# A change to a kernel

A Trainium2 kernel in raw Bass. Each change is traced through the code before it is run; then its result is given, and at the end why.

## The inputs

From the reference program:

~~~python
D_MODEL = 1024
BATCH = 1
SEQ = 512
DEPTH = 1
N_META = 16
BLOCK = 128
WINDOW = 128
PAD_FRONT = BLOCK - N_META
ATTN_HEADS = 8
ATTN_KV_HEADS = 2
HEAD_DIM = 64
ROPE_THETA = 10000.0
ATTN_Q_W = ATTN_HEADS * HEAD_DIM
ATTN_KV_W = ATTN_KV_HEADS * HEAD_DIM
GLA_HEADS = 4
GLA_KEY_DIM = 64
GLA_VAL_DIM = 128
GLA_K_W = GLA_HEADS * GLA_KEY_DIM
GLA_V_W = GLA_HEADS * GLA_VAL_DIM
GLA_GATE_RANK = 16
GLA_GATE_NORM = 16.0
GLA_CHUNK = 64
N_GROUPS = 4
EXPERTS_PER_GROUP = 8
EXPERT_TOP_K = 2
EXPERT_FF = 256
NORM_EPS = 1e-6
MASK_VALUE = -1e30
IN_WIDTHS = (ATTN_Q_W, ATTN_KV_W, ATTN_KV_W,
             GLA_K_W, GLA_K_W, GLA_V_W, GLA_V_W,
             GLA_GATE_RANK,
             D_MODEL, D_MODEL)
IN_TOTAL = sum(IN_WIDTHS)
kernel_name = "hybrid_swa_sink_gla_hmoe_meta"
_drawn_inputs = setup_inputs
def setup_inputs(seed: int = 0) -> dict:
    key = jax.random.key(seed)
    ks = jax.random.split(key, 20)
    f32 = jnp.float32
    def nrm(k, shape, scale):
        return jax.random.normal(k, shape, f32) * scale
    L = DEPTH
    E = EXPERTS_PER_GROUP
    return {
        "x": nrm(ks[0], (BATCH, SEQ, D_MODEL), 1.0),
        "meta_tokens": nrm(ks[1], (N_META, D_MODEL), 1.0),
        "norm1_w": 1.0 + nrm(ks[2], (L, D_MODEL), 0.02),
        "w_in": nrm(ks[3], (L, D_MODEL, IN_TOTAL), D_MODEL ** -0.5),
        "q_norm_w": 1.0 + nrm(ks[4], (L, HEAD_DIM), 0.02),
        "k_norm_w": 1.0 + nrm(ks[5], (L, HEAD_DIM), 0.02),
        "attn_sinks": nrm(ks[6], (L, ATTN_HEADS), 0.5),
        "gla_gate_up": nrm(ks[7], (L, GLA_GATE_RANK, GLA_K_W), GLA_GATE_RANK ** -0.5),
        "gla_gate_bias": nrm(ks[8], (L, GLA_K_W), 0.02),
        "gla_norm_w": 1.0 + nrm(ks[9], (L, GLA_VAL_DIM), 0.02),
        "w_attn_branch": nrm(ks[10], (L, ATTN_Q_W, D_MODEL), ATTN_Q_W ** -0.5),
        "w_gla_branch": nrm(ks[11], (L, GLA_V_W, D_MODEL), GLA_V_W ** -0.5),
        "w_out": nrm(ks[12], (L, D_MODEL, D_MODEL), D_MODEL ** -0.5),
        "norm2_w": 1.0 + nrm(ks[13], (L, D_MODEL), 0.02),
        "router_group": nrm(ks[14], (L, D_MODEL, N_GROUPS), D_MODEL ** -0.5),
        "router_expert": nrm(ks[15], (L, N_GROUPS, D_MODEL, E), D_MODEL ** -0.5),
        "expert_w_gate": nrm(ks[16], (L, N_GROUPS, E, D_MODEL, EXPERT_FF), D_MODEL ** -0.5),
        "expert_w_up": nrm(ks[17], (L, N_GROUPS, E, D_MODEL, EXPERT_FF), D_MODEL ** -0.5),
        "expert_w_down": nrm(ks[18], (L, N_GROUPS, E, EXPERT_FF, D_MODEL), EXPERT_FF ** -0.5),
    }
def setup_inputs(seed=0):
    import zlib
    import numpy as np
    out = dict(_drawn_inputs(seed))
    spreads = {}
    factors = {'q_norm_w': 8.0,
     'k_norm_w': 7.59,
     'attn_sinks': 8.0,
     'gla_gate_bias': 7.129,
     'gla_norm_w': 3.216,
     'norm2_w': 2.89}
    for name, (base, spread) in spreads.items():
        noise = np.random.default_rng([zlib.crc32(name.encode()), seed]).standard_normal(out[name].shape)
        drawn = base * np.exp(spread * noise) if base else spread * noise
        out[name] = __import__('jax').numpy.asarray(drawn.astype(out[name].dtype))
    for name, factor in factors.items():
        out[name] = (out[name] * factor).astype(out[name].dtype)
    return out
~~~

## The kernel

This version passes the check below. Parts that the changes do not touch are left out, as marked.

~~~python
from contextlib import ExitStack
import numpy as np
import concourse.bass as bass
from concourse import mybir
F32 = mybir.dt.float32
F32R = mybir.dt.float32r
U32 = mybir.dt.uint32
I32 = mybir.dt.int32
ALU = mybir.AluOpType
ACT = mybir.ActivationFunctionType
AX = mybir.AxisListType
D = 1024
T = 512
P = 128
NB = T // P
KT = D // P
NM = 16
XC = NM + T
HQ, HKV, DH = 8, 2, 64
GH, GK, GV = 4, 64, 128
GC = 64
NCH = T // GC
RANK = 16
NG, EPG, FF = 4, 8, 256
NE = NG * EPG
EPS = 1e-6
SCALE = DH ** -0.5
NEG = -1e30
CW = 256
SLOT = 64
PAIRS = NE // 2
BODIES = PAIRS // 2
GU_BANK = (0, 1)
H_BANK = (2, 3)
DOWN_BANKS = ((4, 5), (6, 7))
ROWS_BANKS = (0, 1, 2, 3)
W_BANKS = (4, 7)
OH_BANK = (5, 6)
SCATTER_BANKS = (4, 7, 5, 6)
QA, KA, QG, KG, VG, RG, GD, GA, GG = 0, 512, 768, 1024, 1280, 1792, 2304, 2320, 3344
LOGITS = 2 * NG + NE
WO = 22
CST = {}
# ... lines 44 to 48 left out
NCST = _o
def shape_tables():
    c = np.zeros((P, NCST), np.float32)
    def put(name, value):
        a, b = CST[name]
        c[:value.shape[0], a:b] = value.reshape(value.shape[0], -1)
# ... lines 55 to 61 left out
    def angles(pos):
        a = pos.astype(np.float32)[..., None] * inv
        return (np.concatenate([np.cos(a), np.cos(a)], -1), np.concatenate([-np.sin(a), np.sin(a)], -1))
# ... lines 65 to 70 left out
    put("slots", np.tile(np.arange(1, SLOT + 1, dtype=np.float32), (P, 1)))
# ... lines 72 to 79 left out
    def __init__(self, tiles, full, free, families):
        self.tiles, self.full, self.free, self.families = tiles, full, free, families
        self.uses = [0] * len(tiles)
        self.turn = {f: 0 for f in families}
        self.where = {}
    def take(self, pe, family, name):
        ring = self.families[family]
        b = ring[self.turn[family] % len(ring)]
        self.turn[family] += 1
        if self.uses[b]:
            pe.wait_ge(self.free[b], self.uses[b])
        self.uses[b] += 1
        self.where[name] = (b, self.uses[b])
        return self.tiles[b]
    def done(self, name):
        return self.full[self.where[name][0]]
    def filled(self, name):
        b, n = self.where[name]
        return self.full[b], n
    def get(self, name):
        return self.tiles[self.where[name][0]]
    def read(self, name):
        return self.free[self.where[name][0]]
    def emptied(self, name):
        b, n = self.where[name]
        return self.free[b], n
def weight_chunks():
    out = [("gd", GD, RANK, KT), ("qg", QG, CW, KT), ("kg", KG, CW, KT), ("vg", VG, CW, KT), ("vg", VG + CW, CW, KT),
           ("kva", KA, CW, KT), ("qa", QA, CW, KT), ("qa", QA + CW, CW, KT), ("rg", RG, CW, KT), ("rg", RG + CW, CW, KT)]
    for q in range(4):
        out += [("ga", GA + q * CW, CW, KT), ("gg", GG + q * CW, CW, KT)]
    for half in range(2):
        out += [("wg", half * 512, 512, 4), ("wa", half * 512, 512, 4)]
    out += [("wo", q * CW, CW, KT) for q in range(4)]
    return out
CHUNKS = weight_chunks()
NCHUNK = len(CHUNKS)
EARLY_DMAS = 2
CONST_DMAS = 16
def split_buffer(c):
    return c % 2 if c < WO else (2, 3, 0, 1)[c - WO]
def last_unit(c):
    kind = CHUNKS[c][0]
    if kind in ("gd", "kg", "vg", "kva"):
        return ("unit", c, "m")
    return ("unit", c, 1 if kind in ("qg", "ga", "gg") else 3)
def schedule():
# ... lines 127 to 151 left out
    for b in range(NB):
        s += [("unit", 9, b)] + ([("glao", NB - 1)] if b == 0 else []) + [("qT", b), ("ognorm", b)]
    pairs = [(b, i) for b in range(NB) for i in range(4)]
    def product(n):
        b, i = pairs[n]
        return [("PV", b, i)] + ([("onorm", b)] if i == 3 else [])
    for c in range(10, 18):
        s += [("prep", c + 1)]
        for u in range(2):
            n = 2 * (c - 10) + u
            b, i = pairs[n]
            s += [("unit", c, u)] + (product(n - 2) if n >= 2 else [])
            s += [("S", b, i)] + ([("PT",) + pairs[n - 1]] if n >= 1 else [])
            if i == 2:
                s += [("ogT", b)] + ([("oT", b - 1)] if b >= 1 else [])
            s += [("sig", c, u)]
    s += [("prep", 19), ("unit", 18, 0)] + product(14) + [("PT",) + pairs[15], ("unit", 18, 1)] + product(15)
    s += [("unit", 18, 2), ("oT", NB - 1), ("unit", 18, 3)]
    s += [("prep", 20)] + [("unit", 19, u) for u in range(4)]
    s += [("prep", 21), ("unit", 20, 0), ("prep", 22), ("unit", 20, 1), ("unit", 20, 2), ("prep", 23), ("unit", 20, 3), ("hi", 24)]
    s += [("unit", 21, u) for u in range(4)] + [("lo", 24), ("hi", 25)]
    for n in range(4 * NB):
        s += [("unit", WO + n % 4, n // 4)] + ([("lo", 25)] if n == 0 else [])
        s += [("hT", n - 1)] if n >= 1 else []
        s += [("rstd", (n - 4) // 4)] if n >= 4 and n % 4 == 0 else []
        s += [("logit", n - 2)] if n >= 2 else []
        s += [("rank", (n - 8) // 4)] if n >= 8 and n % 4 == 0 else []
        s += [("route", (n - 5) // 4)] if n >= 5 and n % 4 == 1 else []
        s += [("weigh", (n - 6) // 4)] if n >= 6 and n % 4 == 2 else []
    s += [("hT", 15), ("rstd", 3), ("logit", 14), ("logit", 15), ("rank", 2), ("route", 3), ("rank", 3)]
    return s
SCHEDULE = schedule()
def layer_kernel(nc, x, meta_tokens, norm1_w, w_in, q_norm_w, k_norm_w, attn_sinks, gla_gate_up, gla_gate_bias,
                 gla_norm_w, w_attn_branch, w_gla_branch, w_out, norm2_w, router_rows, norm2_rows,
                 expert_w_gate, expert_w_up, expert_w_down, table, triangle, rows_hbm, out):
    with ExitStack() as ctx:
        def sb(name, shape, dt=F32):
            return ctx.enter_context(nc.sbuf_tensor(name, shape, dt))
        def sem(name):
            return ctx.enter_context(nc.semaphore(name))
# ... lines 192 to 207 left out
        def C(name, rows=P):
            a, b = CST[name]
            return cst[0:rows, a:b]
# ... lines 211 to 213 left out
        def at(name, offset, shape, dt=F32):
            size = int(np.prod(shape[1:])) * 4
            assert offset + size <= arena_size, (name, offset, size, arena_size)
            return nc.alloc_sbuf_tensor_at(name, shape, dt, offset=arena_start + offset)
# ... lines 218 to 223 left out
        G = 82 * K1
# ... lines 225 to 249 left out
        Q = G + 64 * K1 + 256
# ... lines 251 to 253 left out
        Y = Q + 8 * K1
# ... lines 255 to 264 left out
        def more(name, shape, dt=F32):
            t = at(name, place[0], shape, dt)
            place[0] += (int(np.prod(shape[1:])) * 4 + 31) // 32 * 32
            return t
# ... lines 269 to 290 left out
        WE = arena_size - 96 * K1
# ... lines 292 to 324 left out
        def view(t, rows, groups):
            return t[0:rows, 0:groups * DH].rearrange("p (g d) -> p g d", d=DH)
        tiles = [ctx.enter_context(nc.psum_tensor(f"bank{i}", [P, 512], F32)) for i in range(8)]
# ... lines 328 to 369 left out
        s_dve = sem("vector_chain")
# ... lines 371 to 387 left out
        def sem2(name):
            return [sem(f"{name}{i}") for i in range(2)]
        s_oh = sem2("onehot_built")
        s_tkm = sem2("row_numbers_multiplied")
        s_idx = sem2("row_numbers_ready")
        s_pw = sem("slot_weights_ready")
        s_seen = sem2("row_numbers_seen")
        s_xg = sem2("rows_gathered")
# ... lines 396 to 403 left out
        s_ohTm = sem2("onehot_transposed")
        s_ohT = sem2("onehotT_ready")
        s_down = sem2("down_done")
        s_yhi = sem2("y_hi_ready")
# ... lines 408 to 412 left out
        def w_source(c):
            kind, c0, n, kt = CHUNKS[c]
            if kind == "wa":
                return w_attn_branch[0, :, c0:c0 + n].rearrange("(k p) n -> p k n", p=P)
            if kind == "wg":
                return w_gla_branch[0, :, c0:c0 + n].rearrange("(k p) n -> p k n", p=P)
            if kind == "wo":
                return w_out[0, :, c0:c0 + n].rearrange("(k p) n -> p k n", p=P)
            return w_in[0, :, c0:c0 + n].rearrange("(p k) n -> p k n", k=KT)
        def w_view(t, c):
            kind, c0, n, kt = CHUNKS[c]
            return t[:, 0:kt * n].rearrange("p (k n) -> p k n", k=kt)
        def q_heads(b, g):
            return q_tok[:, b, :].rearrange("p (i g d) -> p g i d", g=2, d=DH)[:, g, :, :]
        def head_before(n, k):
            m = n - k
            return (m // 8, m % 8 // 2, m % 2)
        def chain(eng, s):
            count = [0]
            def link(ins):
                count[0] += 1
                ins.then_inc(s, 1)
                eng.wait_ge(s, count[0])
            return link
        def chunks_of(t):
            return t[:, :, :].rearrange("p j (c t) -> p (j c) t", t=GC)
# ... lines 439 to 456 left out
        def _(pe):
# ... lines 458 to 473 left out
            def cols(t, a, b):
                return lambda k: t[:, k, a:b]
            pe.wait_ge(s_early, EARLY_DMAS * 16)
            pe.wait_ge(s_ones, 1)
            for step in SCHEDULE:
# ... lines 479 to 492 left out
                elif kind == "unit":
                    _, c, u = step
                    name, c0, n, kt = CHUNKS[c]
                    if u == 0:
                        pe.wait_ge(s_lo, c + 1)
                    if c == 0 and u == 0:
                        for k in range(KT - 3, KT):
                            pe.wait_ge(*banks.emptied(("xT", k)))
# ... lines 501 to 503 left out
                    xa, xb = (0, NM) if meta else (NM, XC)
                    if name in ("qg", "gd", "ga", "gg") or name == "kg" and not meta:
                        ps = banks.take(pe, "unit", step)
                        a, b = (0, RANK) if name == "gd" else (u * P, (u + 1) * P)
# ... lines 508 to 513 left out
                    elif name in ("wa", "wg"):
                        if u == 0 and c0 == 0:
                            for b in range(NB):
                                pe.wait_ge(*banks.emptied(("ogT" if name == "wg" else "oT", b)))
# ... lines 518 to 521 left out
                    else:
                        ps = banks.take(pe, "unit", step)
                        last = mm3(ps[:, 0:n], cols(mhi, u * P, (u + 1) * P), cols(mlo, u * P, (u + 1) * P),
                                   cols(wh, 0, n), cols(wl, 0, n), KT, merged=(c0 == 0 and u == 0))
                    last.then_inc(banks.done(step), 1)
                elif kind == "z":
# ... lines 528 to 617 left out
                elif kind == "S":
                    _, b, i = step
                    if i == 0:
                        pe.wait_ge(*banks.emptied(("qT", b)))
                    if i == 0 and b == 0:
                        pe.wait_ge(*banks.emptied("kT"))
                        pe.wait_ge(*banks.emptied("kTm"))
# ... lines 625 to 676 left out
                    for j in range(2):
                        o = (c - WO) * CW + j * P
                        last = nc.tensor.transpose(ps[:, j * P:(j + 1) * P], h[:, b, o:o + P], ident)
                    last.then_inc(banks.done(step), 1)
                elif kind == "logit":
                    n = step[1]
                    b, q = n // 4, n % 4
                    if n == 0:
                        pe.wait_ge(s_router, 1)
                    pe.wait_ge(*banks.emptied(("hT", n)))
                    if q == 0:
                        logit_ps = banks.take(pe, "S", ("logits", b))
                    for k in (2 * q, 2 * q + 1):
                        last = nc.tensor.matmul(logit_ps[:, 0:LOGITS], xnT[b % 2][:, k, :], router[:, k, :],
                                                start=(k == 0), stop=(k == KT - 1))
                    if q == 3:
                        last.then_inc(banks.done(("logits", b)), 1)
                elif kind == "rank":
                    b = step[1]
                    pe.wait_ge(s_choice, b + 1)
                    if b == 0:
                        pe.wait_ge(s_tri, 1)
                        rank_ps = banks.take(pe, "O", "rank")
                    nc.tensor.matmul(rank_ps[:, b * NE:(b + 1) * NE], tri_r[:, :], chosen[:, b, :], start=(b == 0), stop=False)
                    later = NB - b
                    last = nc.tensor.matmul(rank_ps[:, (b + 1) * NE:(NB + 1) * NE].rearrange("p (a e) -> p a e", e=NE), ones[:, :],
                                            chosen[:, b:b + 1, :].to_broadcast([P, later, NE]), start=False, stop=(b == NB - 1))
                    if b == NB - 1:
                        last.then_inc(s_ranked, 1)
            def oh(s, b):
                return onehot[:, b, s * P:(s + 1) * P]
            def slot_matmul(s, j, a, z):
                for b in range(NB):
                    last = nc.tensor.matmul(tiles[W_BANKS[s]][:, a:z], oh(s, b), info[:, b, 2 * j + s, a:z],
                                            start=(b == 0), stop=(b == NB - 1))
                return last
            def onehot_transposes():
                for s in range(2):
                    for b in range(NB):
                        last = nc.tensor.transpose(tiles[OH_BANK[s]][:, b * P:(b + 1) * P], oh(s, b).bitcast(F32), ident)
                    last.then_inc(s_ohTm[s], 1)
            for s in range(2):
                pe.wait_ge(s_oh[s], 1)
                slot_matmul(s, 0, 0, 2).then_inc(s_tkm[s], 1)
            onehot_transposes()
            pe.wait_ge(s_rounds, 1)
            rounds = pe.value_load(rounds_i[0:1, 0:1], min_val=1, max_val=T // SLOT)
            with pe.Fori(0, rounds) as r:
                def slot_values(j):
                    for s in range(2):
                        pe.wait_ge(s_oh[s], r * BODIES + j + 1)
                        slot_matmul(s, j, 0, 6).then_inc(s_tkm[s], 1)
                def row_transposes(j):
                    for s in range(2):
                        pe.wait_ge(s_xg[s], 16 * (r * BODIES + j) + 16)
                        for half in range(2):
                            g = 2 * s + half
                            for k in range(4):
                                c = (4 * half + k) * P
                                last = nc.tensor.transpose(tiles[ROWS_BANKS[g]][:, k * P:(k + 1) * P], xg[:, s, c:c + P], ident)
                            last.then_inc(s_xt[g], 1)
                def expert_gate_up(i, s, f):
                    for k in range(KT):
                        for j in range(2):
                            last = nc.tensor.matmul(tiles[GU_BANK[s]][j * SLOT:(j + 1) * SLOT, f * FF:(f + 1) * FF],
                                                    xgT[:, k, s * P + j * SLOT:s * P + (j + 1) * SLOT], we[s][j][f][:, k, :],
                                                    start=(k == 0), stop=(k == KT - 1))
                    return last
                def hidden_transposes(s):
                    for f in range(2):
                        last = nc.tensor.transpose(tiles[H_BANK[s]][:, f * P:(f + 1) * P], hg[s][:, f * P:(f + 1) * P], ident)
                    last.then_inc(s_hTm[s], 1)
                def expert_down(s, half):
                    for f in range(2):
                        for j in range(2):
                            last = nc.tensor.matmul(tiles[DOWN_BANKS[s][half]][j * SLOT:(j + 1) * SLOT, :],
                                                    hT[s][:, f, j * SLOT:(j + 1) * SLOT],
                                                    we[s][j][2][:, f, half * 512:(half + 1) * 512],
                                                    start=(f == 0), stop=(f == 1))
                    return last
                pe.wait_ge(s_info, NB + 1)
                for s in range(2):
                    pe.wait_ge(s_idx[s], r * BODIES + 1)
                    last = slot_matmul(s, 0, 2, 6)
                last.then_inc(s_pwm, 1)
                row_transposes(0)
                pe.wait_ge(s_pw, r * BODIES + 1)
                slot_values(1)
                for s in range(2):
                    pe.wait_ge(s_ohT[s], r * BODIES + 1)
                onehot_transposes()
                for i in range(BODIES):
                    n = r * BODIES + i
                    pe.wait_ge(s_xgT[0], n + 1)
                    pe.wait_ge(s_xgT[1], n + 1)
                    pe.wait_ge(s_wgu[0], 64 * n + 64)
                    expert_gate_up(i, 0, 0)
                    expert_gate_up(i, 0, 1).then_inc(s_gu[0], 1)
                    pe.wait_ge(s_xgT[2], n + 1)
                    pe.wait_ge(s_xgT[3], n + 1)
                    pe.wait_ge(s_wgu[1], 64 * n + 64)
                    expert_gate_up(i, 1, 0)
                    for k in range(4):
                        pe.wait_ge(s_add[k], 2 * n + 1)
                    if i == 0:
                        pe.wait_ge(s_pw, n + 2)
                    if i + 2 < BODIES:
                        slot_values(i + 2)
                    pe.wait_ge(s_hg[0], n + 1)
                    hidden_transposes(0)
                    if i == 0:
                        for s in range(2):
                            pe.wait_ge(s_ohT[s], r * BODIES + 2)
                    if i + 2 < BODIES:
                        onehot_transposes()
                    expert_gate_up(i, 1, 1).then_inc(s_gu[1], 1)
                    if i + 2 < BODIES:
                        pe.wait_ge(s_pw, n + 3)
                        for s in range(2):
                            pe.wait_ge(s_ohT[s], r * BODIES + i + 3)
                    pe.wait_ge(s_hT[0], n + 1)
                    pe.wait_ge(s_wd[0], 32 * n + 32)
                    expert_down(0, 0)
                    pe.wait_ge(s_hg[1], n + 1)
                    hidden_transposes(1)
                    expert_down(0, 1).then_inc(s_down[0], 1)
                    pe.wait_ge(s_hT[1], n + 1)
                    pe.wait_ge(s_wd[1], 32 * n + 32)
                    expert_down(1, 0)
                    expert_down(1, 1).then_inc(s_down[1], 1)
                    if i + 1 < BODIES:
                        row_transposes(i + 1)
                    for s in range(2):
                        pe.wait_ge(s_ylo[s], n + 1)
                    for u in range(8):
                        b, half = u // 2, u % 2
                        if u >= 4:
                            pe.wait_ge(s_add[u % 4], 2 * n + 2)
                        cols_ = slice(half * 512, (half + 1) * 512)
                        for s in range(2):
                            for part in (y_hi, y_lo):
                                last = nc.tensor.matmul(tiles[SCATTER_BANKS[u % 4]][:, :], onehotT[i % 3][s][:, b, :],
                                                        part[s][:, cols_], start=(s == 0 and part is y_hi),
                                                        stop=(s == 1 and part is y_lo))
                        last.then_inc(s_sc[u % 4], 1)
                for s in range(2):
                    pe.wait_ge(s_oh[s], r * BODIES + BODIES + 1)
                    slot_matmul(s, 0, 0, 2).then_inc(s_tkm[s], 1)
                onehot_transposes()
        @block.sync
        def _(sp):
            def load_w(c):
                if c >= 2:
                    sp.wait_ge(s_lo, c - 1)
                sp.dma_start(w_view(wraw[c % 2], c), w_source(c)).then_inc(s_w[c % 2], 16)
# ... lines 832 to 842 left out
            def load(pair, s, gate_up, slots=(0, 1)):
                for j in slots:
                    e = pair * 2 + j
                    for i, w in ((0, expert_w_gate), (1, expert_w_up)) if gate_up else ((2, expert_w_down),):
                        src = w[0].rearrange("g e a n -> (g e) a n")[bass.ds(e, 1), :, :]
                        src = src.rearrange("o (p k) n -> p (o k) n", p=P) if gate_up else \
                            src.rearrange("o (k p) n -> p (o k) n", p=P)
                        sp.dma_start(we[s][j][i][:, :, :], src).then_inc((s_wgu if gate_up else s_wd)[s], 16)
            def reload(i, n):
                for s in range(2):
                    sp.wait_ge(s_gu[s], n)
                    load(2 * i + s, s, True)
                for s in range(2):
                    sp.wait_ge(s_down[s], n)
                    load(2 * i + s, s, False)
# ... lines 858 to 885 left out
        def _(act):
# ... lines 887 to 890 left out
            def squares(src, rows, width):
                if norms[0]:
                    act.wait_ge(s_mean2, norms[0])
                norms[0] += 1
                nc.scalar.activation(n_sq[0:rows, 0:width], src, ACT.Square).then_inc(s_square, 1)
            def exps(b):
                act.wait_ge(s_rdiff, b + 1)
                nc.scalar.activation(group[:, b, 3, :], logits[:, b, 0:NG], ACT.Exp, scale=b1[:, b, 5:6], bias=b1[:, b, 6:7],
                                     accum_out=b1[:, b, 8:9]).then_inc(s_rexp, 1)
                nc.scalar.activation(b1[:, b, 9:10], b1[:, b, 7:8], ACT.Exp, scale=b1[:, b, 5:6]).then_inc(s_rexp, 1)
            for step in SCHEDULE:
# ... lines 902 to 940 left out
                elif kind == "unit":
                    _, c, u = step
                    name, c0, n, kt = CHUNKS[c]
                    if name == "wa":
# ... lines 945 to 947 left out
                        continue
                    if name == "vg" and c == 4 or name == "qa" and c == 7 or name in ("wg", "wo"):
                        continue
                    if name in ("ga", "gg") and (c, u) == (10, 0):
                        act.wait_ge(*banks.filled(("glao", NB - 1)))
                    if (c, u) == (11, 0):
# ... lines 954 to 960 left out
                    elif name == "qg":
                        nc.scalar.activation(g_q[:, u, :], ps[:, :], ACT.Copy, scale=GK ** -0.5).then_inc(banks.read(step), 1)
                    elif name == "kg" and u != "m":
                        nc.scalar.activation(g_k[:, u, :], ps[:, :], ACT.Copy).then_inc(banks.read(step), 1)
                    elif name == "kg":
# ... lines 966 to 1040 left out
                    b = step[1]
                    act.wait_ge(*banks.filled(step))
                    dst, s = (ohi, s_ohi) if kind == "oT" else (oghi, s_oghi)
                    ps = banks.get(step)[:, :].rearrange("p (j t) -> p j t", j=4)
                    nc.scalar.activation(dst[:, :, b * P:(b + 1) * P], ps, ACT.Copy).then_inc(s, 1)
                elif kind == "hT":
                    n = step[1]
                    q, b = n % 4, n // 4
                    if n in (0, 3):
                        act.wait_ge(s_lo, WO + (3 if n == 0 else 4))
                    if q == 0 and b >= 2:
                        act.wait_ge(*banks.filled(("logits", b - 2)))
                    act.wait_ge(*banks.filled(step))
                    nc.scalar.activation(xnT[b % 2][:, 2 * q:2 * q + 2, :], banks.get(step)[:, 0:CW].rearrange("p (k t) -> p k t", k=2),
                                         ACT.Copy).then_inc(banks.read(step), 1)
                    if n >= 2:
                        act.wait_ge(s_sq2, n - 1)
                    nc.scalar.activation(square[n % 2][:, :], h[:, b, q * CW:(q + 1) * CW], ACT.Square,
                                         accum_out=b1[:, b, q:q + 1]).then_inc(s_sq2, 1)
                elif kind == "rstd":
                    b = step[1]
                    if b >= 2:
                        act.wait_ge(s_xsd[b - 2], 16)
                    act.wait_ge(s_r2, b + 1)
                    nc.scalar.activation(xs[b % 2][:, :].rearrange("p (k c) -> p c k", k=KT),
                                         h[:, b, :].rearrange("p (c k) -> p c k", k=KT), ACT.Copy,
                                         scale=b1[:, b, 5:6]).then_inc(s_xs_loc[b], 1)
                elif kind == "weigh":
                    exps(step[1])
            exps(NB - 1)
            act.wait_ge(s_rexp, 2 * NB)
            nc.scalar.activation(group[:, NB - 1, 3, 0:1], b1[:, NB - 1, 9:10], ACT.Silu)
            def onehot_out(j, m):
                for s in range(2):
                    act.wait_ge(s_ohTm[s], m + 1)
                    nc.scalar.activation(onehotT[j % 3][s][:, :, :].rearrange("p b t -> p (b t)"), tiles[OH_BANK[s]][:, :],
                                         ACT.Copy).then_inc(s_ohT[s], 1)
            def row_numbers(j, m):
                for s in range(2):
                    act.wait_ge(s_seen[s], m + 1)
                    act.wait_ge(s_tkm[s], m + 1)
                    nc.scalar.activation(row_no[:, 2 * j + s:2 * j + s + 1], tiles[W_BANKS[s]][:, 0:1], ACT.Identity,
                                         bias=C("no_row")).then_inc(s_idx[s], 1)
            row_numbers(0, 0)
            onehot_out(0, 0)
            act.wait_ge(s_rounds, 1)
            rounds = act.value_load(rounds_i[0:1, 0:1], min_val=1, max_val=T // SLOT)
            with act.Fori(0, rounds) as r:
                def hidden_out(s, n):
                    act.wait_ge(s_hTm[s], n + 1)
                    nc.scalar.activation(hT[s][:, :, :].rearrange("p f t -> p (f t)"),
                                         tiles[H_BANK[s]][:, 0:2 * P], ACT.Copy).then_inc(s_hT[s], 1)
                onehot_out(1, r * BODIES + 1)
                row_numbers(1, r * BODIES + 1)
                for i in range(BODIES):
                    n = r * BODIES + i
                    for s in range(2):
                        act.wait_ge(s_gu[s], n + 1)
                        nc.scalar.activation(hs[s][:, :], tiles[GU_BANK[s]][:, 0:FF], ACT.Silu).then_inc(s_silu[s], 1)
                        if s == 0:
                            if i + 2 < BODIES:
                                row_numbers(i + 2, r * BODIES + i + 2)
                            hidden_out(0, n)
                            if i + 2 < BODIES:
                                onehot_out(i + 2, r * BODIES + i + 2)
                    hidden_out(1, n)
                    for s in range(2):
                        act.wait_ge(s_down[s], n + 1)
                        for half in range(2):
                            nc.scalar.activation(y_hi[s][:, half * 512:(half + 1) * 512],
                                                 tiles[DOWN_BANKS[s][half]][:, :], ACT.Copy).then_inc(s_yhi[s], 1)
                row_numbers(0, r * BODIES + BODIES)
                onehot_out(0, r * BODIES + BODIES)
        @block.vector
        def _(dve):
            link = chain(dve, s_dve)
            norms = [0]
            def norm_mean(src, rows, groups, width):
                norms[0] += 1
                c0 = 8 * (norms[0] % 2)
                mean = stat[0:rows, c0:c0 + groups]
                dve.wait_ge(s_square, norms[0])
                if norms[0] > 2:
                    dve.wait_ge(s_norm, norms[0] - 2)
                link(nc.vector.tensor_reduce(mean, src, AX.X, ALU.add))
                nc.vector.tensor_scalar(mean, mean, 1.0 / width, EPS,
                                        ALU.mult, ALU.add).then_inc(s_mean2, 1)
            nc.vector.memset(stat[:, :], 1.0).then_inc(s_set, 1)
            nc.vector.memset(ones[:, :].bitcast(F32), 1.0).then_inc(s_ones, 1)
            nc.vector.memset(minus_half[:, :], -0.5).then_inc(s_set, 1)
            def tt(o, a, b, op):
                return link(nc.vector.tensor_tensor(o, a, b, op))
            def bc(t, shape, axis=2):
                return t.unsqueeze(axis).to_broadcast(shape)
            def first_of(n, limit, hits, count, out):
                link(nc.vector.tensor_tensor_scan(count, ones[:, 0:n].bitcast(F32), hits, 0.0, ALU.mult, ALU.add))
                link(nc.vector.scalar_tensor_tensor(out, count, limit, hits, ALU.is_le, ALU.mult))
            def weigh(b):
                dve.wait_ge(s_rexp, 2 * b + 2)
                link(nc.vector.scalar_tensor_tensor(b1[:, b, 10:11], b1[:, b, 9:10], 1.0, b1[:, b, 8:9], ALU.add, ALU.mult))
                link(nc.vector.reciprocal(b1[:, b, 10:11], b1[:, b, 10:11]))
                tt(b1[:, b, 11:12], b1[:, b, 9:10], b1[:, b, 10:11], ALU.mult)
                link(nc.vector.tensor_scalar(in_group[:, b, :], in_group[:, b, :], best[:, b, 1:2], b1[:, b, 10:11],
                                             ALU.is_gt, ALU.mult))
                link(nc.vector.scalar_tensor_tensor(e_tmp[:, b, :], second[:, b, :], b1[:, b, 11:12], in_group[:, b, :],
                                                    ALU.mult, ALU.add))
                parts = info[:, b, :, 2:6].rearrange("p r (j t) -> p r j t", t=2)
                pair_view = e_tmp[:, b, :].rearrange("p (r j) -> p r j", j=2)
                link(nc.vector.tensor_copy(parts[:, :, :, 0], pair_view))
                nc.vector.tensor_tensor(parts[:, :, :, 1], pair_view, parts[:, :, :, 0].bitcast(F32),
                                        ALU.subtract).then_inc(s_info, 1)
            for step in SCHEDULE:
                kind = step[0]
# ... lines 1154 to 1179 left out
                elif kind == "unit":
                    _, c, u = step
                    name, c0, n, kt = CHUNKS[c]
                    if name == "vg" and c == 4:
                        dve.wait_ge(*banks.filled(step))
                        dst = vgm[:, CW:2 * CW] if u == "m" else vg[:, u, CW:2 * CW]
                        nc.vector.tensor_copy(dst, banks.get(step)[0:NM if u == "m" else P, 0:CW]).then_inc(banks.read(step), 1)
                    elif name == "qa" and c == 7:
                        dve.wait_ge(*banks.filled(step))
                        nc.vector.tensor_copy(q_heads(u, 1), banks.get(step)[:, 0:CW].rearrange("p (i d) -> p i d", d=DH)).then_inc(banks.read(step), 1)
# ... lines 1190 to 1336 left out
                elif kind in ("oT", "ogT"):
                    b = step[1]
                    dst, hi, s = (olo, ohi, s_ohi) if kind == "oT" else (oglo, oghi, s_oghi)
                    dve.wait_ge(s, b + 1)
                    if kind == "ogT" and b == 0:
                        dve.wait_ge(s_ogn, NB)
                    cb = slice(b * P, (b + 1) * P)
                    nc.vector.tensor_tensor(dst[:, :, cb], banks.get(step)[:, :].rearrange("p (j t) -> p j t", j=4),
                                            hi[:, :, cb].bitcast(F32), ALU.subtract).then_inc(banks.read(step), 1)
                elif kind == "rstd":
                    b = step[1]
                    dve.wait_ge(s_sq2, 4 * (b + 1))
                    link(nc.vector.tensor_reduce(b1[:, b, 4:5], b1[:, b, 0:4], AX.X, ALU.add))
                    nc.vector.tensor_scalar(b1[:, b, 4:5], b1[:, b, 4:5], 1.0 / D, EPS, ALU.mult, ALU.add).then_inc(s_m2, 1)
                elif kind == "route":
                    b = step[1]
                    if b == 0:
                        nc.vector.memset(info[:, :, :, 1].bitcast(F32), 0.0)
                        nc.vector.tensor_copy(info[:, :, :, 0], C("tok").unsqueeze(2).to_broadcast([P, NB, PAIRS])).then_inc(s_info, 1)
                    dve.wait_ge(*banks.filled(("logits", b)))
                    nc.vector.tensor_tensor(logits[:, b, :], banks.get(("logits", b))[:, 0:LOGITS], C("pad"),
                                            ALU.add).then_inc(banks.read(("logits", b)), 1)
                    dve.wait_ge(*banks.emptied(("logits", b)))
                    gl, el = logits[:, b, 0:NG], logits[:, b, 2 * NG:].rearrange("p (g e) -> p g e", g=NG)
                    link(nc.vector.max(out=group_max[:, b, :], in_=logits[:, b, 0:2 * NG]))
                    link(nc.vector.tensor_scalar(group[:, b, 0, :], gl, group_max[:, b, 0:1], None, ALU.is_equal))
                    first_of(NG, 1.0, group[:, b, 0, :], group[:, b, 1, :], group[:, b, 2, :])
                    link(nc.vector.tensor_scalar(group[:, b, 0, :], group[:, b, 2, :], 2.0e38, -1.0e38, ALU.mult, ALU.add))
                    tt(in_group[:, b, :].rearrange("p (g e) -> p g e", g=NG), el, bc(group[:, b, 0, :], [P, NG, EPG]), ALU.min)
                    link(nc.vector.max(out=best[:, b, :], in_=in_group[:, b, :]))
                    link(nc.vector.tensor_scalar(e_tmp[:, b, :], in_group[:, b, :], best[:, b, 1:2], None, ALU.is_equal))
                    link(nc.vector.tensor_scalar(b1[:, b, 6:7], best[:, b, 0:1], best[:, b, 1:2], 1.0, ALU.is_equal, ALU.add))
                    first_of(NE, b1[:, b, 6:7], e_tmp[:, b, :], rank[:, b, :], second[:, b, :])
                    nc.vector.scalar_tensor_tensor(chosen[:, b, :], in_group[:, b, :], best[:, b, 1:2], second[:, b, :],
                                                   ALU.is_gt, ALU.add).then_inc(s_choice, 1)
                    dve.wait_ge(s_r2, b + 1)
                    link(nc.vector.tensor_scalar(b1[:, b, 6:7], group_max[:, b, 0:1], b1[:, b, 5:6], -1.0, ALU.mult, ALU.mult))
                    nc.vector.tensor_tensor(b1[:, b, 7:8], best[:, b, 1:2], best[:, b, 0:1], ALU.subtract).then_inc(s_rdiff, 1)
                elif kind == "weigh":
                    weigh(step[1])
            def build_onehot(j, s):
                full = [P, NB, 2, SLOT]
                nc.vector.tensor_tensor(onehot[:, :, s * P:(s + 1) * P].rearrange("p b (e t) -> p b e t", e=2),
                                        C("slots").unsqueeze(1).unsqueeze(1).to_broadcast(full),
                                        rank[:, :, 4 * j + 2 * s:4 * j + 2 * s + 2].unsqueeze(3).to_broadcast(full),
                                        ALU.is_equal).then_inc(s_oh[s], 1)
            dve.wait_ge(s_ranked, 1)
            ps = banks.get("rank")
            nc.vector.scalar_tensor_tensor(rank[:, :, :], ps[:, 0:NB * NE].rearrange("p (b e) -> p b e", e=NE), 1.0,
                                           chosen[:, :, :].bitcast(F32), ALU.add, ALU.mult).then_inc(s_rank, 1)
            dve.wait_ge(s_rank, 2)
            build_onehot(0, 0)
            link(nc.vector.tensor_reduce(n_round[:, 0:1], ps[:, NB * NE:(NB + 1) * NE], AX.X, ALU.max))
            link(nc.vector.tensor_scalar(n_round[:, 4:4 + T // SLOT], C("slots")[:, 0:T // SLOT], float(SLOT), n_round[:, 0:1],
                                         ALU.mult, ALU.is_lt))
            link(nc.vector.tensor_reduce(n_round[:, 1:2], n_round[:, 4:4 + T // SLOT], AX.X, ALU.add))
            nc.vector.tensor_scalar(rounds_i[:, :], n_round[:, 1:2], 1.0, None, ALU.add).then_inc(s_rounds, 1)
            build_onehot(0, 1)
            weigh(NB - 1)
            dve.wait_ge(s_rounds, 1)
            rounds = dve.value_load(rounds_i[0:1, 0:1], min_val=1, max_val=T // SLOT)
            with dve.Fori(0, rounds) as r:
                def slot_weights(j):
                    if j == 0:
                        dve.wait_ge(s_pwm, r + 1)
                    for s in range(2):
                        dve.wait_ge(s_idx[s], r * BODIES + j + 1)
                        for half in range(2):
                            rows = slice(half * SLOT, (half + 1) * SLOT)
                            last = nc.vector.tensor_reduce(pair_w[rows, 2 * j + s:2 * j + s + 1],
                                                           tiles[W_BANKS[s]][rows, 2 + 2 * half:4 + 2 * half], AX.X, ALU.add)
                    last.then_inc(s_pw, 1)
                def rows_weighted(j):
                    for g in range(4):
                        s, half = g // 2, g % 2
                        dve.wait_ge(s_xt[g], r * BODIES + j + 1)
                        nc.vector.tensor_tensor(xgT[:, 4 * half:4 * half + 4, s * P:(s + 1) * P],
                                                tiles[ROWS_BANKS[g]][:, :].rearrange("p (k t) -> p k t", k=4),
                                                bc(norm2[:, 4 * half:4 * half + 4], [P, 4, P]), ALU.mult).then_inc(s_xgT[g], 1)
                def next_onehots(j):
                    for s in range(2):
                        dve.wait_ge(s_ohTm[s], r * BODIES + j)
                    for s in range(2):
                        build_onehot(j, s)
                slot_weights(0)
                next_onehots(1)
                rows_weighted(0)
                slot_weights(1)
                next_onehots(2)
                for i in range(BODIES):
                    n = r * BODIES + i
                    dve.wait_ge(s_pw, n + 1)
                    for s in range(2):
                        dve.wait_ge(s_silu[s], n + 1)
                        nc.vector.scalar_tensor_tensor(hg[s][:, :], tiles[GU_BANK[s]][:, FF:2 * FF], pair_w[:, 2 * i + s:2 * i + s + 1],
                                                       hs[s][:, :], ALU.mult, ALU.mult).then_inc(s_hg[s], 1)
                        if s == 0 and i + 2 < BODIES:
                            slot_weights(i + 2)
                    if i + 3 < BODIES:
                        next_onehots(i + 3)
                    for s in range(2):
                        for half in range(2):
                            cols_ = slice(half * 512, (half + 1) * 512)
                            dve.wait_ge(s_yhi[s], 2 * n + half + 1)
                            last = nc.vector.tensor_tensor(y_lo[s][:, cols_], tiles[DOWN_BANKS[s][half]][:, :],
                                                           y_hi[s][:, cols_].bitcast(F32), ALU.subtract)
                        last.then_inc(s_ylo[s], 1)
                    if i + 1 < BODIES:
                        rows_weighted(i + 1)
                    for u in range(8):
                        b, half = u // 2, u % 2
                        cols_ = slice(half * 512, (half + 1) * 512)
                        dve.wait_ge(s_sc[u % 4], 2 * n + u // 4 + 1)
                        if u == 0:
                            for k in range(4):
                                dve.wait_ge(s_add[k], 2 * n + 1)
                        nc.vector.tensor_tensor(h[:, b, cols_], h[:, b, cols_], tiles[SCATTER_BANKS[u % 4]][:, :],
                                                ALU.add).then_inc(s_add[u % 4], 1)
                for s in range(2):
                    dve.wait_ge(s_ohTm[s], r * BODIES + BODIES)
                nc.vector.tensor_scalar(rank[:, :, :], rank[:, :, :], -float(SLOT), None, ALU.add).then_inc(s_rank, 1)
                dve.wait_ge(s_rank, r + 3)
                for s in range(2):
                    build_onehot(0, s)
        @block.gpsimd
        def _(pool):
            link = chain(pool, s_pool)
            norms = [0]
            def tt(o, a, b, op=ALU.mult):
                return nc.gpsimd.tensor_tensor(o, a, b, op)
            def rms(rows, groups):
                norms[0] += 1
                c0 = 8 * (norms[0] % 2)
                pool.wait_ge(s_mean2, norms[0])
                tt(rstd[0:rows, 0:groups], stat[0:rows, c0:c0 + groups], minus_half[0:rows, 0:groups], ALU.pow)\
                    .then_inc(s_norm, 1)
                pool.wait_ge(s_norm, norms[0])
            def rope(x_, cosw, sinw, xn, t, dst, rows, groups, done, count):
                hh = DH // 2
                rms(rows, groups)
                link(tt(xn, x_, rstd[0:rows, 0:groups].unsqueeze(2).to_broadcast([rows, groups, DH])))
                tt(t[:, :, 0:hh], xn[:, :, hh:DH], sinw[:, :, 0:hh])
                link(tt(t[:, :, hh:DH], xn[:, :, 0:hh], sinw[:, :, hh:DH]))
                link(tt(xn, xn, cosw))
                tt(dst, xn, t, ALU.add).then_inc(done, 1)
                pool.wait_ge(done, count)
            nc.gpsimd.memset(gdT[:, :], 1.0).then_inc(s_set2, 1)
            nc.gpsimd.memset(reset[:, :], 1.0).then_inc(s_reset, 1)
            pool.wait_ge(s_reset, 1)
            nc.gpsimd.memset(reset[:, 0:T:GC], 0.0).then_inc(s_reset, 1)
            for step in SCHEDULE:
# ... lines 1488 to 1521 left out
                elif kind == "qrope":
# ... lines 1523 to 1526 left out
                    rope(q, tab[:, 0, b:b + 1, :].to_broadcast([P, HQ, DH]), tab[:, 1, b:b + 1, :].to_broadcast([P, HQ, DH]),
                         view(n_x, P, HQ), view(n_t, P, HQ), q, P, HQ, s_qrope, b + 1)
                elif kind == "unit" and CHUNKS[step[1]][0] == "rg":
                    _, c, u = step
                    pool.wait_ge(*banks.emptied(step))
# ... lines 1532 to 1565 left out
_INS = ["x", "meta_tokens", "norm1_w", "w_in", "q_norm_w", "k_norm_w", "attn_sinks", "gla_gate_up", "gla_gate_bias",
        "gla_norm_w", "w_attn_branch", "w_gla_branch", "w_out", "norm2_w", "router_rows", "norm2_rows",
        "expert_w_gate", "expert_w_up", "expert_w_down"]
def lay_out(inputs):
    inputs = {k: np.asarray(v) for k, v in inputs.items()}
    rows = np.zeros((P, KT, LOGITS), np.float32)
    rows[:, :, 0:NG] = inputs["router_group"][0].reshape(KT, P, NG).transpose(1, 0, 2)
    rows[:, :, 2 * NG:] = inputs["router_expert"][0].reshape(NG, KT, P, EPG).transpose(2, 1, 0, 3).reshape(P, KT, NE)
    inputs["router_rows"] = rows
    inputs["norm2_rows"] = inputs["norm2_w"][0].reshape(KT, P).T
    return inputs
def kernel(**inputs):
# ... lines 1578 to 1582 left out
    for name in _INS:
        a = np.ascontiguousarray(inputs[name])
        arrays[f"in_{name}"] = a
        args.append(nc.dram_tensor(f"in_{name}", a.shape, mybir.dt.from_np(a.dtype), kind="ExternalInput").ap())
    table = shape_tables()
    arrays["table"] = table
    args.append(nc.dram_tensor("table", table.shape, F32, kind="ExternalInput").ap())
    arrays["triangle"] = np.triu(np.ones((P, P), np.float32), 1)
    args.append(nc.dram_tensor("triangle", (P, P), F32, kind="ExternalInput").ap())
    args.append(nc.dram_tensor("rows_hbm", (T, D), F32, kind="Internal").ap())
    args.append(nc.dram_tensor("out", (1, T, D), F32, kind="ExternalOutput").ap())
# ... lines 1594 to 1597 left out
~~~

## The check

Each version is built for the chip and then run in the instruction-level simulator with its race detector on. The run must end, and the outputs must be finite and agree with the reference within bounds. A version can fail by a data race, a semaphore race, a deadlock, NaN or inf, wrong values, a read of memory that it has not written, or a refusal by the build. The simulator fills memory that was never written with NaN and refuses most reads of bytes that still belong to an earlier tile.

## Change 1, to the kernel above

~~~diff
--- before.py
+++ after.py
@@ -726,8 +726,8 @@
                     for s in range(2):
                         pe.wait_ge(s_oh[s], r * BODIES + j + 1)
                         slot_matmul(s, j, 0, 6).then_inc(s_tkm[s], 1)
-                def row_transposes(j):
-                    for s in range(2):
+                def row_transposes(j, pairs=(0, 1)):
+                    for s in pairs:
                         pe.wait_ge(s_xg[s], 16 * (r * BODIES + j) + 16)
                         for half in range(2):
                             g = 2 * s + half
@@ -759,12 +759,7 @@
                     pe.wait_ge(s_idx[s], r * BODIES + 1)
                     last = slot_matmul(s, 0, 2, 6)
                 last.then_inc(s_pwm, 1)
-                row_transposes(0)
-                pe.wait_ge(s_pw, r * BODIES + 1)
-                slot_values(1)
-                for s in range(2):
-                    pe.wait_ge(s_ohT[s], r * BODIES + 1)
-                onehot_transposes()
+                row_transposes(0, (0,))
                 for i in range(BODIES):
                     n = r * BODIES + i
                     pe.wait_ge(s_xgT[0], n + 1)
@@ -772,6 +767,13 @@
                     pe.wait_ge(s_wgu[0], 64 * n + 64)
                     expert_gate_up(i, 0, 0)
                     expert_gate_up(i, 0, 1).then_inc(s_gu[0], 1)
+                    if i == 0:
+                        row_transposes(0, (1,))
+                        pe.wait_ge(s_pw, n + 1)
+                        slot_values(1)
+                        for s in range(2):
+                            pe.wait_ge(s_ohT[s], n + 1)
+                        onehot_transposes()
                     pe.wait_ge(s_xgT[2], n + 1)
                     pe.wait_ge(s_xgT[3], n + 1)
                     pe.wait_ge(s_wgu[1], 64 * n + 64)
@@ -1090,14 +1092,15 @@
                     act.wait_ge(s_hTm[s], n + 1)
                     nc.scalar.activation(hT[s][:, :, :].rearrange("p f t -> p (f t)"),
                                          tiles[H_BANK[s]][:, 0:2 * P], ACT.Copy).then_inc(s_hT[s], 1)
-                onehot_out(1, r * BODIES + 1)
-                row_numbers(1, r * BODIES + 1)
                 for i in range(BODIES):
                     n = r * BODIES + i
                     for s in range(2):
                         act.wait_ge(s_gu[s], n + 1)
                         nc.scalar.activation(hs[s][:, :], tiles[GU_BANK[s]][:, 0:FF], ACT.Silu).then_inc(s_silu[s], 1)
                         if s == 0:
+                            if i == 0:
+                                row_numbers(1, n + 1)
+                                onehot_out(1, n + 1)
                             if i + 2 < BODIES:
                                 row_numbers(i + 2, r * BODIES + i + 2)
                             hidden_out(0, n)
@@ -1387,11 +1390,11 @@
             dve.wait_ge(s_rank, 2)
             build_onehot(0, 0)
             link(nc.vector.tensor_reduce(n_round[:, 0:1], ps[:, NB * NE:(NB + 1) * NE], AX.X, ALU.max))
+            build_onehot(0, 1)
             link(nc.vector.tensor_scalar(n_round[:, 4:4 + T // SLOT], C("slots")[:, 0:T // SLOT], float(SLOT), n_round[:, 0:1],
                                          ALU.mult, ALU.is_lt))
             link(nc.vector.tensor_reduce(n_round[:, 1:2], n_round[:, 4:4 + T // SLOT], AX.X, ALU.add))
             nc.vector.tensor_scalar(rounds_i[:, :], n_round[:, 1:2], 1.0, None, ALU.add).then_inc(s_rounds, 1)
-            build_onehot(0, 1)
             weigh(NB - 1)
             dve.wait_ge(s_rounds, 1)
             rounds = dve.value_load(rounds_i[0:1, 0:1], min_val=1, max_val=T // SLOT)
@@ -1421,8 +1424,6 @@
                 slot_weights(0)
                 next_onehots(1)
                 rows_weighted(0)
-                slot_weights(1)
-                next_onehots(2)
                 for i in range(BODIES):
                     n = r * BODIES + i
                     dve.wait_ge(s_pw, n + 1)
@@ -1430,6 +1431,9 @@
                         dve.wait_ge(s_silu[s], n + 1)
                         nc.vector.scalar_tensor_tensor(hg[s][:, :], tiles[GU_BANK[s]][:, FF:2 * FF], pair_w[:, 2 * i + s:2 * i + s + 1],
                                                        hs[s][:, :], ALU.mult, ALU.mult).then_inc(s_hg[s], 1)
+                        if s == 0 and i == 0:
+                            slot_weights(1)
+                            next_onehots(2)
                         if s == 0 and i + 2 < BODIES:
                             slot_weights(i + 2)
                     if i + 3 < BODIES:
~~~

### Trace

Step 1. Hunks in diff order, with BODIES = 8 and n = 8r + i.
- PE `row_transposes` gains `pairs`. It uses xg, banks 0 to 3, s_xg and s_xt.
- PE preamble keeps `row_transposes(0, (0,))`. The s=1 transposes, the s_pw wait, `slot_values(1)`, the s_ohT waits and one `onehot_transposes()` leave it.
- PE body i=0: those pieces reappear after the s_gu[0] increment. Banks are 2, 3 (rows), 4, 7 (W) and 5, 6 (OH).
- ACT: `onehot_out(1)`, `row_numbers(1)` move after the first Silu of body 0, in swapped order.
- DVE: `build_onehot(0, 1)` moves to just after the n_round reduce.
- DVE preamble loses `slot_weights(1)`, `next_onehots(2)`. They return after hg[0] in body 0.

Step 2. Row split, body 0. Does gate/up of slot pair 0 need anything from s=1? `expert_gate_up(i, 0, f)` reads xgT columns 0:128. Those are written by rows_weighted g=0 and g=1, which signal s_xgT[0] and s_xgT[1], and PE waits for both at n+1. g=0 and g=1 come from banks 0 and 1, filled by the kept `row_transposes(0, (0,))`. DVE then stands at `s_xt[2] >= 8r+1` until PE finishes gate/up 0 and does pair 1. PE's gate/up waits only on xgT[0], xgT[1] and weights, so there is no cycle here.

Step 3. Bank 0 to 3 hazards.
- Bank 0: gate/up overwrites it after s_xgT[0], so DVE's read is complete.
- Banks 2 and 3: the new late transposes run while ACT reads bank 0 for Silu; the banks differ. In round r>0 their last readers were rows_weighted(7), covered by s_xgT[2] and s_xgT[3], and hidden_out, covered by `s_hT[0]`, `s_hT[1]` in body 7.
- Bank 1: g=1 was read before s_xgT[1]; gate/up 1 writes it later.
- Bank 2 for hidden_transposes(0): PE has already waited s_xgT[2] >= n+1. Bank 3 likewise by s_xgT[3].

The PSUM page makes overlap of two engines on one bank and quadrant an error; none arises in this set.

Step 4. W banks 4 and 7. Before `slot_values(1)` writes columns 0:6, the earlier readers are ACT row_numbers(0) on column 0, closed by PE's `s_idx[s] >= 8r+1`, and DVE slot_weights(0) on columns 2:6, closed by `pe.wait_ge(s_pw, n + 1)`. Then s_tkm goes from n+1 to n+2. ACT's `row_numbers(1, n + 1)` waits s_tkm >= n+2, which matches, and raises s_idx to n+2. DVE `slot_weights(1)` waits s_idx >= n+2 and raises s_pw to n+2. PE's `if i == 0: pe.wait_ge(s_pw, n + 2)` stands before `slot_values(2)`. Each write of the banks is fenced from both readers. In round 1, n=8, the same counts read 9, 10, 10, 10. The previous round's scatter use of banks 4 and 7 is closed by `s_oh[s] >= 8r+9` before the tail slot_matmul, which DVE signals after its adds.

Step 5. OH banks 5 and 6. The second transposes wait `s_ohT[s] >= n+1`, given by the pre-loop or tail onehot_out(0). They raise s_ohTm to n+2. ACT onehot_out(1, n+1) waits exactly n+2 and gives s_ohT n+2. The third transposes wait `s_ohT >= r*BODIES + 2`. After them PE waits `s_pw n+3` and `s_ohT i+3` before expert_down touches banks 4 and 5. Nothing is left unread.

Step 6. onehot buffer. `build_onehot(1, s)` overwrites what slot_matmul(s, 0, 2, 6) and the first transposes read; DVE waits s_pwm in slot_weights(0) and s_ohTm >= 8r+1. `next_onehots(2)` waits s_ohTm >= 8r+2. That increment follows slot_values(1) on PE, and the TensorE page states that matmuls complete in program order. `next_onehots(3)` waits 8r+3, raised by the third transposes, after slot_values(2). No version is overwritten early, and s_oh runs 8r+2, 8r+3, 8r+4 in step with PE's waits.

onehotT: onehot_out(1) writes slot 1, last read by body 7's scatter (7 % 3 = 1). s_ohTm comes from PE transposes issued after that scatter. Bodies 1 and 2 read slots 1 and 2, whose s_ohT counts PE met in body 0.

Step 7. Could body 0 lock up, now that DVE and ACT put three duties inside s=0?
- PE: gate/up 0, rows 1, slot_values(1) (needs s_oh 8r+2, built before rows_weighted), transposes, xgT[2:4], gate/up 1 first half, s_add, s_pw n+2, slot_values(2), s_hg[0], hidden 0, s_ohT n+2, transposes, gate/up 1 second half.
- ACT: Silu 0, row_numbers(1), onehot_out(1), row_numbers(2), hidden_out(0), onehot_out(2), Silu 1.
- DVE: hg[0], slot_weights(1), next_onehots(2), slot_weights(2), hg[1], next_onehots(3).

slot_values(2) needs s_oh 8r+3, given once the second transposes and s_idx n+2 exist. Of PE's work, both need only earlier parts. Silu 1 needs the third transposes, which need onehot_out(1), already passed on ACT. Every dependency points backwards. Bodies 1 to 5 keep the old sequence, and 6 and 7 skip the `i + 2` parts; their counts are untouched.

Step 8. The swapped ACT order: row_numbers(1) also waits `s_seen[s] >= n+2`. The increments of s_seen to n+2 and the gathers stand in left-out Pool lines. The name suggests that they come with the gather of body 0, which does not need the moved work; a reuse wait on xg for body 1 would need s_xt n+1, for s=1 now provided in body 0 before slot_values(1). That remains an unseen risk, as do the sync engine's first weight loads: gate/up 0 now waits s_wgu[0] ahead of the pair 1 transposes.

Step 9. pair_w. Body 0 reads columns 0 and 1 after `dve.wait_ge(s_pw, n + 1)`. slot_weights(1) writes columns 2 and 3 after hg[0]. Body 1 waits s_pw >= 8r+2 before reading them, so the same-engine read-after-write warned of on the VectorE page has a semaphore. Body 2's columns are covered by 8r+3.

Step 10. `build_onehot(0, 1)` moved up. It reads rank, finished by `s_rank >= 2`, and slots. The rank bank is still read by the n_round reduce. Does s_oh[1] now let PE overwrite it? The reduce is wrapped in `link`, which waits for completion before the build issues, so s_oh[1] still implies that it is over. The reduce's n_round result is likewise complete for the following tensor_scalar. PE's early slot_matmul reads info columns 0:2, while the later weigh(3) writes 2:6: disjoint. The round's 2:6 read waits `s_info, NB + 1`.

Step 11. Weighing. No operand form, shape or allocation is new; `pairs=(0,)` and `(1,)` cover g 0 to 3 once. The riskiest new access is the write of W banks 4 and 7 by slot_values(1) inside body 0, closed by `pe.wait_ge(s_pw, n + 1)`, with the next write closed by the s_pw n+2 wait. The residual doubt is a deadlock through unseen Pool or sync waits. The forecast is that the version passes.

Verdict before the run: it passes the check (chance of passing: 90 in 100).

### Result

The version passed the check. It also gave the right result on a Trainium2 chip.

## Why change 1 passed

A near version failed with a data race:

~~~text
PsumBankConflict: PSUM bank conflict (core 0): PE WRITE(bank7) and the earlier DVE READ(bank7) both use PSUM bank 7, partitions 0-31, and nothing orders them: the earlier instruction is DVE instruction #466 and engine PE is only synchronized with DVE instructions through #465.
Prior Instruction I-6620 : DVE TensorReduce out=[dt.float32@n_round_137_set:[[12, 128], [1, 1]]] in=[dt.float32@bank7_set+128:[[512, 128], [1, 32]]] op=AluOpType.max axis=AxisListType.X  update:S[vector_chain]++1
[cut]
~~~

From that version to this one:

~~~diff
--- before.py
+++ after.py
@@ -1390,6 +1390,6 @@
             dve.wait_ge(s_rank, 2)
             build_onehot(0, 0)
+            link(nc.vector.tensor_reduce(n_round[:, 0:1], ps[:, NB * NE:(NB + 1) * NE], AX.X, ALU.max))
             build_onehot(0, 1)
-            link(nc.vector.tensor_reduce(n_round[:, 0:1], ps[:, NB * NE:(NB + 1) * NE], AX.X, ALU.max))
             link(nc.vector.tensor_scalar(n_round[:, 4:4 + T // SLOT], C("slots")[:, 0:T // SLOT], float(SLOT), n_round[:, 0:1],
                                          ALU.mult, ALU.is_lt))
~~~

The place that could most easily have broken is the moved `build_onehot(0, 1)`. Its `s_oh[1]` increment lets PE run `slot_matmul(1, 0, 0, 2)`, which writes `tiles[W_BANKS[1]]`, bank 7. The rank product `ps` also lies in bank 7, and the `n_round` reduce still reads it.

The reduce now stands in front of the build, inside `link`. `link` adds `ins.then_inc(s, 1)` and `eng.wait_ge(s, count[0])`, so the reduce has completed before DVE issues the build that releases PE. The earlier `build_onehot(0, 0)` releases only bank 4, and PE then waits for `s_oh[1]`.

The near version had the build in front of the reduce. Its message names a PE write of bank 7 against DVE instruction #466, the `TensorReduce` into `n_round` from `bank7_set+128`, with PE synchronized only through #465. That #465 is the build is likely, since the message does not name it. Different columns did not help: the PSUM page makes the bank and 32-partition quadrant the unit of conflict, and the message reports the bank and partitions 0-31.

In the earlier passing kernel the build came after the whole linked `n_round` sequence. The work moved into body 0 is fenced separately, by `pe.wait_ge(s_pw, n + 1)` before `slot_values(1)` and by the matching `s_tkm`, `s_idx` and `s_ohTm` counts.

The trace in hindsight. The forecast was right. Step 10 decided the case: it asked whether `s_oh[1]` lets PE overwrite the rank bank and closed the question with `link`. Step 11 ranked the write by `slot_values(1)` as riskiest, while the near version failed at the place of step 10.

The recount of steps 4 to 6 gives the same semaphore values.

Step 8 rested on left-out Pool and sync lines and guessed at their waits. The pass settles its deadlock doubt for the run made, and the chip run gave the right result. Input draws other than those run are not run.

To carry over. When an instruction whose increment releases PE moves earlier on DVE, check that every DVE read of the PSUM bank PE will then write has completed before it, counting by bank and quadrant and not by columns.
